# A change to a kernel

A Trainium2 kernel in raw Bass. Each change is traced through the code before it is run; then its result is given, and at the end why.

## The inputs

From the reference program:

~~~python
D_MODEL = 1024
BATCH = 1
SEQ = 1024
DEPTH = 1
RWKV_HEADS = 8
RWKV_HEAD_DIM = 64
RWKV_DIM = RWKV_HEADS * RWKV_HEAD_DIM
DECAY_LORA = 64
ICLR_LORA = 64
GATE_LORA = 128
RWKV_GN_EPS = 64e-5
FOX_HEADS = 8
FOX_HEAD_DIM = 64
FOX_DIM = FOX_HEADS * FOX_HEAD_DIM
Q_BLOCK = 128
SSM_HEADS = 16
SSM_HEAD_DIM = 64
SSM_DIM = SSM_HEADS * SSM_HEAD_DIM
SSM_GROUPS = 2
SSM_STATE = 128
CONV_WIDTH = 4
SSD_CHUNK = 128
SSM_CONV_DIM = SSM_DIM + 2 * SSM_GROUPS * SSM_STATE
NORM_EPS = 1e-5
N_BRANCHES = 3
RWKV_COLS = 3 * RWKV_DIM + DECAY_LORA + ICLR_LORA + GATE_LORA
FOX_COLS = 3 * FOX_DIM + FOX_HEADS
SSM_COLS = SSM_DIM + SSM_CONV_DIM + SSM_HEADS
GATE_COLS = N_BRANCHES * D_MODEL
OFF_FOX = RWKV_COLS
OFF_SSM = OFF_FOX + FOX_COLS
OFF_GATE = OFF_SSM + SSM_COLS
IN_COLS = OFF_GATE + GATE_COLS
N_EXPERTS = 32
N_EXPERT_GROUPS = 4
EXPERTS_PER_GROUP = N_EXPERTS // N_EXPERT_GROUPS
TOP_K = 2
D_EXPERT = 512
DISPATCH_BLOCK = 128
DEEPNORM_ALPHA = (2 * DEPTH) ** 0.25
~~~

The reference program's inputs, by name, type and shape:

~~~text
x: float32 [1, 1024, 1024]
w_in: float32 [1, 1024, 8984]
rwkv_mu: float32 [1, 1792]
rwkv_w0: float32 [1, 512]
rwkv_w_up: float32 [1, 64, 512]
rwkv_a0: float32 [1, 512]
rwkv_a_up: float32 [1, 64, 512]
rwkv_g_up: float32 [1, 128, 512]
rwkv_k_k: float32 [1, 512]
rwkv_k_a: float32 [1, 512]
rwkv_r_k: float32 [1, 512]
rwkv_gn_g: float32 [1, 512]
rwkv_gn_b: float32 [1, 512]
fox_f_bias: float32 [1, 8]
ssm_conv_w: float32 [1, 4, 1536]
ssm_conv_b: float32 [1, 1536]
ssm_dt_bias: float32 [1, 16]
ssm_a_log: float32 [1, 16]
ssm_d: float32 [1, 16]
ssm_norm_g: float32 [1, 1024]
gate_bias: float32 [1, 3, 1024]
w_br_rwkv: float32 [1, 512, 1024]
w_br_fox: float32 [1, 512, 1024]
w_br_ssm: float32 [1, 1024, 1024]
w_out: float32 [1, 1024, 1024]
ln1_g: float32 [1, 1024]
ln1_b: float32 [1, 1024]
router_w: float32 [1024, 32]
router_bias: float32 [32]
exp_w_gate: float32 [1, 32, 1024, 512]
exp_w_up: float32 [1, 32, 1024, 512]
exp_w_down: float32 [1, 32, 512, 1024]
ln2_g: float32 [1, 1024]
ln2_b: float32 [1, 1024]
~~~

## The kernel

This version passes the check below. Parts that the changes do not touch are left out, as marked.

~~~python
from contextlib import ExitStack
import numpy as np
import concourse.bass as bass
from concourse import mybir
F32 = mybir.dt.float32
F32R = mybir.dt.float32r
BF16 = mybir.dt.bfloat16
I32 = mybir.dt.int32
U32 = mybir.dt.uint32
ALU = mybir.AluOpType
ACT = mybir.ActivationFunctionType
AX = mybir.AxisListType
P = 128
D = 1024
T = 1024
KD = D // P
NT = T // P
HALF = 512
RH, HD = 8, 64
RT = RH * HD // P
FH = 8
SH, SG, SN = 16, 2, 128
ST = SH * HD // P
NCONV = 12
TAPS = 4
E, EG, EPG = 32, 4, 8
DE = 512
FF = DE // P
OVER = 15
N_BLOCKS = E + OVER
N_LISTED = N_BLOCKS + N_BLOCKS % 2
# ... lines 32 to 37 left out
T_Z, T_XBC = 22, 30
T_GATE = 42
N_TILES = 66
GATES_IN_SI = [3 * KD - 2, 3 * KD - 1]
GATES_IN_RI, GATES_IN_RC, GATE_IN_FA, GATE_IN_RO = [KD + 5, KD + 6], [KD + 7], KD + 4, KD + 3
GATES_AHEAD = [GATE_IN_RO, GATE_IN_FA] + GATES_IN_RI + GATES_IN_RC
# ... lines 44 to 50 stand in the diff
MATS = {}
_at = 0
for _name, _n in (("ident", P), ("ones", P), ("before", P), ("before_or_at", P), ("head_ones", P), ("experts", E),
                  ("group_of", E), ("slot0", N_LISTED), ("row0", 16), ("over_ids", 16),
                  ("reset", T)):
    MATS[_name] = _at
# ... lines 57 to 59 left out
def constant_matrices():
    m = np.zeros((P, N_MATS), np.float32)
    i, j = np.arange(P)[:, None], np.arange(P)[None, :]
    def put(name, what):
        m[:, MATS[name]:MATS[name] + what.shape[1]] = what
    put("ident", (i == j) * 1.0)
    put("ones", np.ones((P, P)))
# ... lines 67 to 77 left out
class Chain:
    def __init__(self, eng, sem, per_round=0):
        self.eng, self.sem, self.n, self.base, self.per_round = eng, sem, 0, 0, per_round
    def round(self, i):
        assert self.n in (0, self.per_round) or self.base is None, (self.n, self.per_round)
        self.base, self.n = i * self.per_round, 0
    def __call__(self, ins):
        self.n += 1
        ins.then_inc(self.sem, 1)
        self.eng.wait_ge(self.sem, self.base + self.n)
    def done(self):
        assert self.n == self.per_round, (self.n, self.per_round)
class Space:
# ... lines 91 to 102 left out
    def sb(self, name, shape, dt=F32):
        return self.ctx.enter_context(self.nc.sbuf_tensor(f"{self.stage}_sb_{name}", shape, dt))
    def ps(self, name, shape, dt=F32):
        return self.ctx.enter_context(self.nc.psum_tensor(f"{self.stage}_ps_{name}", shape, dt))
    def sem(self, name):
        self.sems.append(self.nc.alloc_semaphore(f"{self.stage}_{name}"))
        return self.sems[-1]
    def block(self):
        return self.nc.Block(no_gpsimd_drain=True)
def wait_apart(eng, sem, value, stood):
    eng.wait_ge(sem, value)
    eng.sem_inc(stood, 1)
def col(k, name, i=0):
    return k.cols[:, bass.ds(i + COLS[name], 1)]
def mat(k, name, n=P, at=0):
    m, at = (k.rwkv_mats, at - RWKV_MATS) if MATS[name] >= RWKV_MATS else (k.mats, at)
    return m[:, MATS[name] + at:MATS[name] + at + n]
# ... lines 120 to 126 left out
def project_parts(nc, out, w, x, halves=(0, 1)):
# ... lines 128 to 133 left out
def split(eng, high, low, full, rounded, count, done, stood):
    eng.sem_inc(stood, 1)
    eng.tensor_copy(high, full).then_inc(rounded, 1)
    wait_apart(eng, rounded, count, stood)
    eng.tensor_tensor(low, full, high, ALU.subtract).then_inc(done, 1)
class SplitWeights:
    def __init__(self, s, used, k):
        self.full = s.sb("w", [P, KD, P])
        self.high, self.low = [k.next_high, s.sb("w_high", [P, KD, P], F32R)], [k.next_low, s.sb("w_low", [P, KD, P], F32R)]
        self.loaded, self.rounded, self.ready, self.stood = (s.sem(n) for n in (
# ... lines 144 to 161 left out
class HalvedWeights:
    HK = KD // 2
    def __init__(self, s, used, k):
        self.full = s.sb("w", [P, self.HK, P])
        self.high, self.low = [k.next_high, s.sb("w_high", [P, KD, P], F32R)], [k.next_low, s.sb("w_low", [P, KD, P], F32R)]
        self.loaded, self.rounded, self.ready, self.stood = (s.sem(n) for n in (
# ... lines 168 to 189 left out
class UnitWeights:
    HK = KD // 2
    def __init__(self, s, used, k):
        self.full = s.sb("w", [P, self.HK, P])
        self.high, self.low = ([t[:, b * self.HK:(b + 1) * self.HK, :] for b in range(2)] for t in (k.next_high, k.next_low))
        self.loaded, self.rounded, self.ready, self.stood = (s.sem(n) for n in (
# ... lines 196 to 209 left out
BLK = 32
PER_HEAD = P // BLK
def rwkv_inputs(nc, k):
    with Space(nc, "ri") as s:
# ... lines 214 to 226 left out
        ps_x, ps_t = s.ps("x", [P, 2, HALF]), s.ps("t", [P, 2, HALF])
        (up_loaded, ch_out, tok_out, v_out, pairs_out, lb_in, inv_out) = (s.sem(n) for n in (
            "up_loaded", "ch_out", "tok_out", "v_out", "pairs_out", "lb_in", "inv_out"))
        (projected, lora_w, lora_a, norm_sum, bonus_sum, pairs_done, turned, v_turned) = (s.sem(n) for n in (
            "projected", "lora_w", "lora_a", "norm_sum", "bonus_sum", "pairs_done", "turned", "v_turned"))
# ... lines 232 to 261 left out
        with s.block() as block:
# ... lines 263 to 410 left out
                        last = nc.tensor.transpose(by_chunk(out)[:, c, :], src(c), mat(k, "ident"))
# ... lines 412 to 641 left out
            def _(dve):
# ... lines 643 to 712 left out
                for j in range(BLK - 1):
                    below, cols = BLK - 1 - j, j + 1
                    shape = [P, 2, below, cols]
# ... lines 716 to 726 left out
def rwkv_chunks(nc, k):
    with Space(nc, "rc") as s:
# ... lines 729 to 735 left out
        x, xt = ([k.room[:, 5 + 2 * n + b, :].rearrange("p (h t) -> p h t", h=RH) for b in range(2)] for n in range(2))
# ... lines 737 to 742 left out
        ps_l = [s.ps(f"l{n}", [P, HALF]) for n in range(2)]
# ... lines 744 to 752 left out
        zeroed, stood, s_summed = [s.sem(f"zeroed{b}") for b in range(2)], s.sem("stood"), s.sem("s_summed")
# ... lines 754 to 772 left out
        with s.block() as block:
# ... lines 774 to 805 left out
            def _(pe):
                mm = nc.tensor.matmul
# ... lines 808 to 871 left out
                def through(back, n):
                    c, b, first = back
                    if n == 0:
# ... lines 875 to 877 left out
                        for h in range(RH):
                            cols = slice(h * HD, h * HD + HD)
# ... lines 880 to 976 left out
            def _(act):
                copy = nc.scalar.copy
# ... lines 979 to 1008 left out
                def keep_gate(c):
# ... lines 1010 to 1013 left out
                    nc.scalar.activation(gate, ps_g[:, :, :].rearrange("p a b -> p (a b)"), ACT.Sigmoid,
                                         bias=col(k, "gate_bias", g)).then_inc(gate_kept, 1)
# ... lines 1016 to 1035 left out
def rwkv_merge(nc, k):
    with Space(nc, "ro") as s:
        g_up = [s.sb(f"g_up{b}", [P, P]) for b in range(2)]
        yc, sq, sd = ([s.sb(f"{n}{b}", [P, T]) for b in range(2)] for n in ("yc", "sq", "sd"))
        yn = s.sb("yn", [P, T])
        eps = s.sb("eps", [P, 1])
        high_o, low_o = (s.sb(f"{n}_o", [P, RT, T], F32R) for n in ("high", "low"))
        w_b = s.sb("w_b", [P, RT, P])
        high_b, low_b = ([s.sb(f"{m}_b{b}", [P, RT, P], F32R) for b in range(2)] for m in ("high", "low"))
# ... lines 1045 to 1063 left out
        with s.block() as block:
# ... lines 1065 to 1190 left out
            def _(dve):
                nc.vector.memset(eps[:, :], RWKV_EPS).then_inc(eps_set, 1)
                link = Chain(dve, last)
                def center(i):
                    dve.wait_ge(summed, i + 1)
                    if i >= 2:
                        dve.wait_ge(sq_ready, i - 1)
                    nc.vector.scalar_tensor_tensor(yc[i % 2][:, :], flat(ps_m[0]), -1.0 / HD, k.rwkv_oT[:, i, :],
                                                   ALU.mult, ALU.add).then_inc(centered, 1)
# ... lines 1200 to 1232 left out
DT_AT, SMALL, LOW_AT = 32, 48, 64
def fox_project(nc, k):
    with Space(nc, "fp") as s:
# ... lines 1236 to 1240 left out
        qk_high, qk_low = ([s.sb(f"qk_{n}{b}", [P, T], F32R) for b in range(2)] for n in ("high", "low"))
        c_high, c_low = (s.sb(f"c_{n}", [FH, T], F32R) for n in ("high", "low"))
        raw, ab, ln, sums = (k.room[0:SMALL, 6 + n, :] for n in range(4))
        fs, ds = slice(0, FH), slice(DT_AT, SMALL)
        carry, dt = k.room[0:SMALL, 4, :], ab[ds, :]
        bias, a_exp = s.sb("bias", [SMALL, 1]), s.sb("a_exp", [SMALL, 1])
        last_row = k.room[:, 5, KD * SMALL:KD * SMALL + P]
        qk_d = k.fox_qk.rearrange("n (t two) d s -> n t (two d) s", two=2)
        ps = [s.ps(f"t{b}", [P, 2, HALF]) for b in range(2)]
# ... lines 1250 to 1255 left out
        rounded, v_ready, small_ready, cums_stored, stood = (s.sem(n) for n in (
# ... lines 1257 to 1267 left out
        with s.block() as block:
# ... lines 1269 to 1344 left out
            def _(act):
                def keep_high(n):
                    act.wait_ge(projected, n + 3)
                    act.wait_ge(stored[n % 2], 32 * (n // 2) + 32)
                    nc.scalar.activation(qk_high[n % 2][:, :], ps[n % 2][:, :, :].rearrange("p a b -> p (a b)"), ACT.Copy,
                                         scale=HD ** -0.5 if n < pairs else 1.0).then_inc(copied, 1)
# ... lines 1351 to 1391 left out
                v.tensor_copy(last_row[:, :], mat(k, "ident")[:, P - 1:P].to_broadcast([P, P])).then_inc(row_ready, 1)
# ... lines 1393 to 1433 left out
def fox_attend(nc, k):
    with Space(nc, "fa") as s:
        PAIRS, LONG, QW = NT // 2, NT // 2, 32
# ... lines 1437 to 1445 left out
        ps_t, ps_u = s.ps("t", [P, NT, P]), s.ps("u", [P, LONG, P])
# ... lines 1447 to 1472 left out
        with s.block() as block:
# ... lines 1474 to 1492 left out
            def _(pe):
# ... lines 1494 to 1496 left out
                mm = nc.tensor.matmul
# ... lines 1498 to 1520 left out
                        t = nc.tensor.transpose(ps_u[:, j, :], p_short[:, j * P:(j + 1) * P], mat(k, "ident"))
# ... lines 1522 to 1527 left out
                        t = nc.tensor.transpose(ps_t[:, j, :], p_long[:, j * P:(j + 1) * P], mat(k, "ident"))
# ... lines 1529 to 1532 left out
                        t = nc.tensor.transpose(ps_t[:, j, :], p_long[:, j * P:(j + 1) * P], mat(k, "ident"))
# ... lines 1534 to 1571 left out
                        m = nc.tensor.transpose(ps_t[:, (i % 2) * 4 + t, :], o[:, i, t * P:(t + 1) * P], mat(k, "ident"))
                    m.then_inc(o_turned, 1)
            @block.scalar
            def _(act):
# ... lines 1576 to 1579 left out
                nc.scalar.activation(gate, ps_t[:, :, :].rearrange("p c t -> p (c t)"), ACT.Sigmoid,
                                     bias=col(k, "gate_bias", GATE_IN_FA)).then_inc(gate_kept, 1)
# ... lines 1582 to 1636 left out
                v.tensor_copy(eye[:, :], mat(k, "ident")).then_inc(consts, 1)
                v.tensor_scalar(far[:, :], mat(k, "before"), NEG, None, ALU.mult).then_inc(consts, 1)
# ... lines 1639 to 1679 left out
def ssm_inputs(nc, k):
    with Space(nc, "si") as s:
        spare = k.mixer_oT.rearrange("p a t -> p (a t)")
        raw = spare[:, 2 * T:3 * T + 8]
        acc = [spare[:, b * T:(b + 1) * T] for b in range(2)]
        out = [s.sb(f"out{b}", [P, T]) for b in range(2)]
        ps = [s.ps(f"t{b}", [P, 2, HALF]) for b in range(2)]
        ps_t = s.ps("turn", [P, NT, P])
        projected, copied, convolved, silu_done, kept, turned, turn_copied = (s.sem(n) for n in (
# ... lines 1689 to 1700 left out
        with s.block() as block:
# ... lines 1702 to 1719 left out
                        m = nc.tensor.transpose(ps_t[:, c, :], out[b][:, c * P:(c + 1) * P], mat(k, "ident"))
# ... lines 1721 to 1738 left out
            def _(act):
# ... lines 1740 to 1762 left out
                nc.scalar.activation(out[0][:, :], ps[0][:, :, :].rearrange("p a b -> p (a b)"), ACT.Sigmoid,
                                     bias=col(k, "gate_bias", GATES_IN_SI[0])).then_inc(gate_kept, 1)
# ... lines 1765 to 1787 left out
            def _(dve):
# ... lines 1789 to 1804 left out
                    link(nc.vector.tensor_scalar(a, raw[:, 8:8 + T], tap(t, 3), col(k, "conv_b", t), ALU.mult, ALU.add))
# ... lines 1806 to 1809 left out
                def scale(t):
# ... lines 1811 to 1827 left out
def ssm_mix(nc, k):
    PAIRS, PER = SH // 2, ST // SG
    with Space(nc, "sm") as s:
# ... lines 1831 to 1835 left out
        eps, started = s.sb("eps", [P, 1]), s.sb("started", [P, NT, SH])
# ... lines 1837 to 1855 left out
        with s.block() as block:
# ... lines 1857 to 1887 left out
            def _(pe):
                mm = nc.tensor.matmul
# ... lines 1890 to 1935 left out
                def sums(g):
# ... lines 1937 to 1961 left out
            def _(act):
# ... lines 1963 to 1990 left out
                def root(g):
# ... lines 1992 to 2037 left out
            def _(dve):
# ... lines 2039 to 2082 left out
                    v.scalar_tensor_tensor(y(i), y(i), col(k, "ssm_d", i), flat(ps_y), ALU.mult, ALU.add).then_inc(y_taken, 1)
# ... lines 2084 to 2090 left out
                def norm(g, lo, hi):
                    dve.wait_ge(inv_done, g + 1)
                    dve.wait_ge(squared, PER * (g + 1))
                    for j in range(lo, hi):
                        t = PER * g + j
                        v.scalar_tensor_tensor(y(t), y(t), col(k, "norm_g", t), acc[:, :], ALU.mult, ALU.mult).then_inc(normed, 1)
# ... lines 2097 to 2122 left out
def merge_branch(nc, k, n, made):
    n_c, at, o = RT, n * RT, k.mixer_oT
    with Space(nc, f"mg{n}") as s:
        w_b = s.sb("w_b", [P, RT, P])
        high_b, low_b = ([s.sb(f"{m}_b{b}", [P, RT, P], F32R) for b in range(2)] for m in ("high", "low"))
# ... lines 2128 to 2250 left out
def merge_ssm(nc, k):
    gates = [k.mixer_oT[:, c, :] for c in range(RT)] + [k.ssm[:, ST + c, :] for c in range(NCONV - ST)]
    with Space(nc, "mg2") as s:
        term = [k.ssm_zs, k.ssm_acc]
        banks = [s.ps(f"g{b}", [P, 2, HALF]) for b in range(4)]
        ps = banks[2:] + banks[:2]
        (used, gate_kept, o_rounded, o_ready, termed, summed, before_in) = (s.sem(m) for m in (
            "used", "gate_kept", "o_rounded", "o_ready", "termed", "summed", "before_in"))
        y_gated, y_squared, squares_summed, root_done, inv_done, normed, eps_set = (s.sem(m) for m in (
            "y_gated", "y_squared", "squares_summed", "root_done", "inv_done", "normed", "eps_set"))
        PER = ST // SG
        last, eps = k.ssm[:, ST - 1, :], s.sb("eps", [P, 1])
# ... lines 2263 to 2272 left out
        with s.block() as block:
            @block.sync
            def _(sp):
# ... lines 2276 to 2278 left out
                for i in range(KD):
# ... lines 2280 to 2290 left out
                    sp.dma_start(w.full[:, :, :], k.w_br[i, :, 2 * RT:2 * RT + ST, :]).then_inc(w.loaded, 16)
# ... lines 2292 to 2299 left out
            def _(pe):
                pe.sem_inc(used, 2)
                for t in range(n_own):
                    if t >= 4:
                        pe.wait_ge(gate_kept, t - 3)
                    if t == 3:
                        pe.wait_ge(root_done, 1)
# ... lines 2307 to 2319 left out
                            nc.tensor.matmul(ps[3][:, half, :], mat(k, "ones"), k.ssm_acc[:, at], start=True, stop=False)
                            m = nc.tensor.matmul(ps[3][:, half, :], mat(k, "ones"), k.ssm_zs[:, at], start=False, stop=True)
                        m.then_inc(squares_summed, 1)
                for i in range(KD):
# ... lines 2324 to 2329 left out
                    for half in range(2):
                        q = slice(half * HALF, (half + 1) * HALF)
                        for c in range(ST):
                            if i == 0:
                                pe.wait_ge(o_ready, half * ST + c + 1)
# ... lines 2335 to 2340 left out
            def _(act):
# ... lines 2342 to 2349 left out
                nc.scalar.activation(k.ssm_acc[:, :], flat(ps[3]), ACT.Ln, bias=eps[:, :], scale=1.0 / (PER * P)
                                     ).then_inc(root_done, 1)
                act.wait_ge(root_done, 1)
                nc.scalar.activation(k.ssm_acc[:, :], k.ssm_acc[:, :], ACT.Exp, scale=-0.5).then_inc(inv_done, 1)
                for i in range(n_own):
# ... lines 2355 to 2357 left out
                    if i == n_own - 2:
                        act.wait_ge(half_left, 1)
                        act.wait_ge(normed, PER)
                        for half in range(2):
                            if half == 1:
                                act.wait_ge(used, n_own + 2)
                            for c in range(ST):
                                nc.scalar.copy(k.x_high[:, c, tokens[half]], k.ssm[:, c, tokens[half]]).then_inc(o_rounded, 1)
                act.wait_ge(k.w_out_in[0], 16)
                act.wait_ge(o_ready, 2 * ST)
                nc.scalar.copy(k.first_w_high, k.w_out_raw[0]).then_inc(first_w_rounded, 1)
                act.wait_ge(k.w_out_in[1], 16)
                nc.scalar.copy(k.second_w_high, k.w_out_raw[1]).then_inc(second_w_rounded, 1)
                act.wait_ge(second_w_rounded, 1)
            @block.vector
            def _(dve):
                nc.vector.memset(eps[:, :], NORM_EPS).then_inc(eps_set, 1)
                nc.vector.scalar_tensor_tensor(last, last, col(k, "ssm_d", ST - 1), flat(k.last_y), ALU.mult, ALU.add).then_inc(taken, 1)
# ... lines 2376 to 2382 left out
                for t in range(PER, ST):
                    nc.vector.scalar_tensor_tensor(k.ssm[:, t, :], k.ssm[:, t, :], col(k, "norm_g", t), k.ssm_acc[:, :],
                                                   ALU.mult, ALU.mult).then_inc(normed, 1)
                dve.wait_ge(normed, PER)
                for half in range(2):
                    for c in range(ST):
                        dve.wait_ge(o_rounded, half * ST + c + 1)
                        nc.vector.tensor_tensor(k.x_low[:, c, tokens[half]], k.ssm[:, c, tokens[half]],
                                                k.x_high[:, c, tokens[half]], ALU.subtract).then_inc(o_ready, 1)
                dve.wait_ge(before_in, 16)
                for i in range(KD - 1):
# ... lines 2394 to 2404 left out
                    if i == 2:
                        dve.wait_ge(first_w_rounded, 1)
                        nc.vector.tensor_tensor(k.first_w_low, k.w_out_raw[0], k.first_w_high, ALU.subtract).then_inc(first_w_ready, 1)
# ... lines 2408 to 2410 left out
                for half, ready in ((0, (half_done, 1)), (1, (used, n_own + KD + 2))):
# ... lines 2412 to 2417 left out
                    if half == 0:
                        dve.wait_ge(summed, KD - 1)
                        dve.wait_ge(last_summed, 1)
                        dve.wait_ge(first_rounded, 1)
                        nc.vector.tensor_tensor(k.first_low, k.merged[:, :, 0:P], k.first_high, ALU.subtract).then_inc(first_ready, 1)
                dve.wait_ge(last_summed, 2)
                dve.wait_ge(first_ready, 1)
def layer_norm(nc, dve, link, r, out, ln, mv, stats, sd, halves, stood, aggregated, wait_root):
    v = nc.vector
# ... lines 2427 to 2438 stand in the diff
    idx_of, cand, sel, oh1, oh2 = (t[:, lo:hi, :] for t in (*grids, k.sel, *k.chosen))
    best, first, second, g_one, g_best = (t[:, 0:n_t * EG] for t in rows)
    def first_of_max(values, index, n, width, one_hot, value):
        shape = [P, n, width]
        link(v.tensor_reduce(value, values, AX.X, ALU.max))
        link(tt(one_hot, values, value.unsqueeze(2).to_broadcast(shape), ALU.is_lt))
        link(v.scalar_tensor_tensor(one_hot, one_hot, float(P), index, ALU.mult, ALU.add))
        link(v.tensor_reduce(first[:, 0:n], one_hot, AX.X, ALU.min))
        link(tt(one_hot, index, first[:, 0:n].unsqueeze(2).to_broadcast(shape), ALU.is_equal))
# ... lines 2448 to 2451 left out
    link(tt(sel, k.aff[:, lo:hi, :], bias[:, :].unsqueeze(1).to_broadcast([P, n_t, E]), ALU.add))
    first_of_max(by_group(sel), by_group(idx_of), n_t * EG, EPG, by_group(oh1), best)
    link(v.scalar_tensor_tensor(cand, oh1, NEG, sel, ALU.mult, ALU.add))
    first_of_max(by_group(cand), by_group(idx_of), n_t * EG, EPG, by_group(oh2), second)
    link(tt(second, second, best, ALU.add))
    first_of_max(by_tile(second), idx_of[:, :, 0:EG], n_t, EG, by_tile(g_one), g_best[:, 0:n_t])
    of_group = g_one.unsqueeze(2).to_broadcast([P, n_t * EG, EPG])
    link(tt(by_group(oh1), by_group(oh1), of_group, ALU.mult))
    link(tt(by_group(oh2), by_group(oh2), of_group, ALU.mult))
def out_project(nc, k):
    with Space(nc, "op") as s:
        w_raw = k.w_out_raw
        w_high = [k.first_w_high, k.second_w_high] + [s.sb(f"w_high{n}", [P, 2, D], F32R)[:, :, :] for n in (2, 3)]
        w_low = [k.first_w_low] + [s.sb(f"w_low{n}", [P, 2, D], F32R)[:, :, :] for n in (1, 2, 3)]
        high, low = ([first, s.sb(f"{n}1", [P, KD, P], F32R)] for n, first in (("high", k.first_high), ("low", k.first_low)))
        r = [s.sb(f"r{b}", [P, D]) for b in range(2)]
        x1 = [s.sb(f"x1{b}", [P, D]) for b in range(2)]
# ... lines 2469 to 2479 stand in the diff
        x_in = [s.sem(f"x_in{b}") for b in range(2)]
        stored = [s.sem(f"stored{b}") for b in range(2)]
        w_in = k.w_out_in
        w_rounded, w_ready, high_ready, low_ready = (s.sem(n) for n in ("w_rounded", "w_ready", "high_ready", "low_ready"))
        (ln_in, router_in, projected, mixed, aggregated, root_done, x1_ready, turned, turn_copied,
         logits_done, logits_copied, aff_ready, eps_set, last, halves, stood) = (s.sem(n) for n in (
             "ln_in", "router_in", "projected", "mixed", "aggregated", "root_done", "x1_ready", "turned",
             "turn_copied", "logits_done", "logits_copied", "aff_ready", "eps_set", "last",
# ... lines 2488 to 2493 stand in the diff
                    body(2 * i + b, b)
        with s.block() as block:
            @block.sync
            def _(sp):
                for b in range(2):
                    sp.sem_inc(stored[b], 16)
                for n in range(2):
                    sp.dma_start(ln[:, n, :], k.ln1[n:n + 1, :].partition_broadcast(P)).then_inc(ln_in, 16)
                sp.dma_start(w_r[:, :, :], k.router_w).then_inc(router_in, 16)
                sp.dma_start(b_r[:, :], k.router_b.partition_broadcast(P)).then_inc(router_in, 16)
                def load(t, b):
                    sp.dma_start(r[b][:, :], x_rows[bass.ds(t, 1)].rearrange("a p d -> (a p) d")).then_inc(x_in[b], 16)
                def store(t, b):
                    sp.wait_ge(x1_ready, t + 3)
                    sp.dma_start(x1_rows[bass.ds(t, 1)].rearrange("a p d -> (a p) d"), x1[b][:, :]).then_inc(stored[b], 16)
                load(0, 0)
                load(1, 1)
# ... lines 2511 to 2516 stand in the diff
                for b in range(2):
                    sp.wait_ge(stored[b], 16 + 8 * NT)
            @block.gpsimd
            def _(pool):
                def round_off(t, b):
                    pool.wait_ge(projected, t + 1)
                    nc.gpsimd.tensor_copy(high[b][:, :, :], k.merged[:, :, bass.ts(t, P)]).then_inc(high_ready, 1)
                pool.sem_inc(high_ready, 1)
                round_off(1, 1)
                with pool.Fori(1, NT // 2) as i:
# ... lines 2527 to 2529 left out
            def _(pe):
                mm = nc.tensor.matmul
                pe.sem_inc(projected, 2)
                def part(b, h, d):
                    at = slice(h * HALF, (h + 1) * HALF)
                    return times(nc, ps[b][:, h, :], (high[b][:, d, :], low[b][:, d, :]),
                                 (w_high[d // 2][:, d % 2, at], w_low[d // 2][:, d % 2, at]), d == 0, d == KD - 1)
# ... lines 2537 to 2544 left out
                def mix(t, b, halves=(0, 1)):
                    if halves[0] == 0:
                        pe.wait_ge(low_ready, t + 1)
                        pe.wait_ge(mixed, t + 1)
                    for h in halves:
                        for d in range(KD):
                            m = part(b, h, d)
# ... lines 2552 to 2572 stand in the diff
                        turn(2 * i + b - 1, 1 - b)
                        logits(2 * i + b - 2, b)
                mix(NT - 2, 0)
                turn(NT - 3, 1)
                logits(NT - 4, 0)
                logits(NT - 3, 1)
                mix(NT - 1, 1, (0,))
# ... lines 2580 to 2588 stand in the diff
            def _(act):
                act.sem_inc(turn_copied, 2)
                act.sem_inc(logits_copied, 2)
                act.sem_inc(logits_done, 2)
                act.wait_ge(eps_set, 1)
                for n in range(2, KD // 2):
                    act.wait_ge(w_in[n], 16)
# ... lines 2596 to 2616 stand in the diff
                        out_of_psum(2 * i + b - 1, 1 - b)
                        keep_logits(2 * i + b - 2, b)
                out_of_psum(NT - 3, 1)
# ... lines 2620 to 2636 stand in the diff
            def _(dve):
                v = nc.vector
                v.memset(eps[:, :], LN_EPS).then_inc(eps_set, 1)
                dve.sem_inc(mixed, 2)
                dve.sem_inc(x1_ready, 2)
                dve.sem_inc(turned, 2)
                def rest(t, b):
                    dve.wait_ge(high_ready, t + 1)
                    dve.wait_ge(projected, t + 1)
                    v.tensor_tensor(low[b][:, :, :], k.merged[:, :, bass.ts(t, P)], high[b][:, :, :], ALU.subtract
                                    ).then_inc(low_ready, 1)
                dve.sem_inc(low_ready, 1)
                for n in range(1, KD // 2):
                    if n == KD // 2 - 1:
                        rest(1, 1)
# ... lines 2652 to 2657 stand in the diff
                    link.base = t * 3
                    dve.wait_ge(x_in[b], (t - b) * 8 + 16)
                    dve.wait_ge(projected, t + 3)
                    v.scalar_tensor_tensor(r[b][:, :], r[b][:, :], ALPHA, ps[b][:, :, :].rearrange("p a b -> p (a b)"),
                                           ALU.mult, ALU.add).then_inc(mixed, 1)
# ... lines 2663 to 2682 stand in the diff
def route(nc, k):
    with Space(nc, "rt") as s:
        def grid(name):
            return s.sb(name, [P, NT, E])
        eq, pos = (grid(n) for n in ("eq", "pos"))
        oh1, oh2 = k.chosen
        filled = s.sb("filled", [P, E, NT - 1])
        both, upto, before, again = (s.sb(n, [P, E * NT]) for n in ("both", "upto", "before", "again"))
# ... lines 2691 to 2701 left out
        ps_idle, IDLE_PRODUCTS = s.ps("idle", [P, HALF]), 6
# ... lines 2703 to 2705 left out
        with s.block() as block:
            @block.vector
            def _(dve):
                v, link = nc.vector, Chain(dve, last)
# ... lines 2710 to 2715 left out
                tt(before[:, :], upto[:, :], both[:, :], ALU.subtract).then_inc(picked, 1)
# ... lines 2717 to 2719 left out
                link(v.tensor_tensor_scan(iota[:, :], mat(k, "ones"), mat(k, "ones"), -1.0, ALU.mult, ALU.add))
                dve.wait_ge(counted, 1)
                more = [P, E, NT - 1]
                link(tt(filled[:, :, :], ps_count[:, 0:E].unsqueeze(2).to_broadcast(more),
                        mat(k, "slot0", NT - 1, 1).unsqueeze(1).to_broadcast(more), ALU.is_gt))
                link(v.tensor_reduce(over[:, :], filled[:, :, :], AX.X, ALU.add))
                link(v.tensor_tensor_scan(over_end[:, :], one_e[:, :], over[:, :], 0.0, ALU.mult, ALU.add))
                link(tt(over_slot[:, :], over_end[:, :], over[:, :], ALU.subtract))
                link(ts(over_slot[:, :], over_slot[:, :], float(P), float((E - 1) * P), ALU.mult, ALU.add))
                link(tt(over_slot[:, :], over_slot[:, :], mat(k, "slot0", E), ALU.subtract))
                dve.wait_ge(ranked, 1)
                link(ts(pos[:, :, :], ps_rank[:, :, :], float(P), None, ALU.is_ge))
                link(tt(pos[:, :, :], pos[:, :, :], over_slot[:, :].unsqueeze(1).to_broadcast([P, NT, E]), ALU.mult))
# ... lines 2733 to 2741 left out
                shape = [P, NT, N_LISTED]
                for j in range(2):
# ... lines 2744 to 2746 left out
                    tt(at_place[:, j], iota[:, :].unsqueeze(1).to_broadcast([P, NT, P]),
                       place[:, :, j:j + 1].to_broadcast([P, NT, P]), ALU.is_equal).then_inc(listed, 1)
# ... lines 2749 to 2756 left out
            def _(pe):
                mm = nc.tensor.matmul
                pe.wait_ge(picked, 2)
                mm(ps_count[:, 0:E], mat(k, "ones"), by_tile[1][:, NT - 1, :], start=True, stop=True).then_inc(counted, 1)
                mm(ps_rank[:, :, :], mat(k, "before"), by_tile[0], start=True, stop=False)
                pe.wait_ge(picked, 3)
                mm(ps_rank[:, :, :], mat(k, "ones"), by_tile[2], start=False, stop=True).then_inc(ranked, 1)
# ... lines 2764 to 2783 left out
            def _(act):
# ... lines 2785 to 2787 left out
                for part in range(2):
                    for h in range(2):
                        act.wait_ge(k.landing[part][h], 16)
                        nc.scalar.copy(part_half(k.high[part], h), part_half(k.landed[part], h)).then_inc(high_done, 1)
# ... lines 2792 to 2804 left out
def experts(nc, k):
    with Space(nc, "ex") as s:
        high, low = k.high, [s.sb(f"low{n}", [P, KD * DE], F32R) for n in range(3)]
        xb = k.xb
        gate, h = s.sb("gate", [P, DE]), s.sb("h", [P, DE])
        xt = [[s.sb(f"xt{b}{i}", [P, KD, P], F32R) for i in range(2)] for b in range(2)]
# ... lines 2811 to 2817 left out
        of_choice, both = [s.sb(f"of_choice{n}", [P, NT]) for n in range(2)], s.sb("both", [P, NT])
        affinity, summed, shared, over_last = (s.sem(n) for n in ("affinity", "summed", "shared", "over_last"))
# ... lines 2820 to 2892 left out
                        m = nc.tensor.transpose(ps_x[:, c, :], xb[b][:, c::KD], mat(k, "ident"))
# ... lines 2894 to 2910 left out
                        m = nc.tensor.transpose(ps_h[:, c, :], h[:, c::FF], mat(k, "ident"))
# ... lines 2912 to 3085 left out
def overflow_experts(nc, k):
    with Space(nc, "ov") as s:
        w_g, w_u, w_d = s.sb("w_g", [P, KD, DE]), s.sb("w_u", [P, KD, DE]), s.sb("w_d", [P, FF, D])
        xb, idx, row, w_idx = k.xb[0], s.sb("idx", [P, 1], U32), s.sb("row", [P, 1], U32), s.sb("w_idx", [P, 1], U32)
        xt, gate, h, ht = s.sb("xt", [P, KD, P]), s.sb("gate", [P, DE]), s.sb("h", [P, DE]), s.sb("ht", [P, FF, P])
# ... lines 3091 to 3109 left out
        with s.block() as block:
# ... lines 3111 to 3128 left out
            def _(pe):
                mm = nc.tensor.matmul
# ... lines 3131 to 3133 left out
                        m = nc.tensor.transpose(ps_x[:, c, :], xb[:, c::KD], mat(k, "ident"))
# ... lines 3135 to 3142 left out
                        m = nc.tensor.transpose(ps_h[:, c, :], h[:, c::FF], mat(k, "ident"))
# ... lines 3144 to 3170 left out
def combine(nc, k):
    with Space(nc, "cb") as s:
        x1 = [k.landed[n][:, :].rearrange("p (t d) -> p t d", d=D) for n in X1_LANDED]
        ln = k.landed[LAST_DOWN][:, :].rearrange("p (t d) -> p t d", d=D)
# ... lines 3175 to 3177 left out
        total, less, spread, sd = ([s.sb(f"{n}{b}", [P, 1]) for b in range(2)] for n in ("total", "less", "spread", "sd"))
        eps = s.sb("eps", [P, 1])
        ps = [s.ps(f"t{b}", [P, 2, HALF]) for b in range(2)]
        stored = [s.sem(f"stored{b}") for b in range(2)]
        y_in = [s.sem(f"y_in{t}") for t in range(NT)]
        (weights_ready, weighted, summed, mean_ready, squared, root_done, inv_ready, scaled, normed, eps_set) = (s.sem(n) for n in (
            "weights_ready", "weighted", "summed", "mean_ready", "squared", "root_done", "inv_ready", "scaled", "normed", "eps_set"))
        out_rows = k.out.rearrange("a (n p) d -> (a n) p d", p=P)
        IDLE_PRODUCTS = 16
        with s.block() as block:
# ... lines 3188 to 3212 left out
            def _(act):
# ... lines 3214 to 3222 left out
                for t in range(NT):
                    b = t % 2
                    act.wait_ge(mean_ready, t + 1)
                    if t >= 2:
                        act.wait_ge(root_done, t - 1)
# ... lines 3228 to 3232 left out
                    nc.scalar.activation(sd[b][:, :], spread[b][:, :], ACT.Sqrt, bias=eps[:, :], scale=1.0 / D
                                         ).then_inc(root_done, 1)
# ... lines 3235 to 3237 left out
            def _(dve):
                v = nc.vector
                v.memset(eps[:, :], LN_EPS).then_inc(eps_set, 1)
# ... lines 3241 to 3250 left out
                def norm(t):
                    b = t % 2
                    dve.wait_ge(squared, t + 1)
                    v.scalar_tensor_tensor(r[b][:, :], r[b][:, :], less[b][:, :], ln[:, 0, :], ALU.add, ALU.mult
                                           ).then_inc(scaled, 1)
                    dve.wait_ge(root_done, t + 1)
                    v.reciprocal(sd[b][:, :], sd[b][:, :]).then_inc(inv_ready, 1)
                    dve.wait_ge(inv_ready, t + 1)
                    dve.wait_ge(scaled, t + 1)
                    if t >= 2:
                        dve.wait_ge(stored[b], 16 * (t // 2))
                    v.scalar_tensor_tensor(res[b][:, :], r[b][:, :], sd[b][:, :], ln[:, 1, :], ALU.mult, ALU.add
                                           ).then_inc(normed, 1)
# ... lines 3264 to 3281 left out
def trunk(nc, aps, stages=None):
    k = Trunk(aps)
    Space.held = []
    with ExitStack() as ctx:
        def sb(name, shape, dt=F32):
            return ctx.enter_context(nc.sbuf_tensor(name, shape, dt))
        k.mats = sb("mats", [P, RWKV_MATS])
        k.cols = sb("cols", [P, N_COLS])
        k.aff, k.sel = sb("aff", [P, NT, E]), sb("sel", [P, NT, E])
# ... lines 3291 to 3296 left out
        room = early.enter_context(nc.sbuf_tensor("room", [P, NCONV - SG, T], F32))
# ... lines 3298 to 3313 left out
        with ExitStack() as mixers:
            def mixer_sb(name, shape, dt=F32):
                return mixers.enter_context(nc.sbuf_tensor(name, shape, dt))
            k.mixer_oT = k.rwkv_oT = k.fox_oT = early.enter_context(
                nc.sbuf_tensor("mixer_oT", [P, RT, T], F32, side="right"))[:, :, :]
# ... lines 3319 to 3336 left out
            k.ssm = ssm_life.enter_context(nc.sbuf_tensor("ssm", [P, NCONV, T], F32, side="right"))
# ... lines 3338 to 3344 left out
            def over_ssm(name, shape, dt=F32):
                return early.enter_context(nc.sbuf_tensor(name, shape, dt, side="right"))[:, :, :]
            over_ssm("ssm_gates", [P, NCONV - ST, T])
# ... lines 3348 to 3354 left out
        with ExitStack() as landing:
            k.xb = [landing.enter_context(nc.sbuf_tensor(f"xb{n}", [P, D], F32)) for n in range(2)]
            k.landed = [landing.enter_context(nc.sbuf_tensor(f"landed{n}", [P, KD * DE], F32)) for n in range(3)]
            k.high = [landing.enter_context(nc.sbuf_tensor(f"high{n}", [P, KD * DE], F32R)) for n in range(3)]
            k.landing = [[landing.enter_context(nc.semaphore(f"landing{n}{h}")) for h in range(2)] for n in range(3)]
# ... lines 3360 to 3363 left out
def lay_out(inputs):
# ... lines 3365 to 3368 left out
    main = np.concatenate([w_in[:, :fox], w_in[:, fox:fox + 1024], w_in[:, ssm:ssm + 1024 + 1536], w_in[:, gate:]], axis=1)
    def tiles(w):
        kk, n = w.shape
        return np.ascontiguousarray(w.reshape(kk // P, P, n // P, P).transpose(2, 1, 0, 3))
    def rows(w):
        return np.ascontiguousarray(w.reshape(w.shape[0] // P, P, w.shape[1]).transpose(1, 0, 2))
    def per_channel(v):
        return v.reshape(-1, P).T
    cols = np.concatenate([
        per_channel(a["rwkv_mu"][0]), per_channel(a["rwkv_w0"][0]), per_channel(a["rwkv_a0"][0]),
# ... lines 3379 to 3385 stand in the diff
        "mats_d": constant_matrices(),
        "cols_d": np.ascontiguousarray(cols),
        "w_tiles": tiles(main),
        "w_fox_v": rows(w_in[:, fox + 1024:fox + 1536]),
        "w_small": rows(np.concatenate([w_in[:, fox + 1536:fox + 1544], np.zeros((D, 24), np.float32),
                                        w_in[:, gate - SH:gate]], axis=1)),
# ... lines 3392 to 3395 left out
        "w_br": np.concatenate([tiles(a["w_br_rwkv"][0]), tiles(a["w_br_fox"][0]), tiles(a["w_br_ssm"][0])], axis=2),
        "w_out": rows(a["w_out"][0]),
        "ln1": np.concatenate([a["ln1_g"], a["ln1_b"]]), "ln2": np.concatenate([a["ln2_g"], a["ln2_b"]]),
# ... lines 3399 to 3402 left out
def kernel(**inputs):
# ... lines 3404 to 3407 left out
    aps = {n: nc.dram_tensor(n, v.shape, mybir.dt.from_np(v.dtype), kind="ExternalInput").ap() for n, v in arrays.items()}
# ... lines 3409 to 3412 left out
~~~

## The check

Each version is built for the chip and then run in the instruction-level simulator with its race detector on. The run must end, and the outputs must be finite and agree with the reference within bounds. A version can fail by a data race, a semaphore race, a deadlock, NaN or inf, wrong values, a read of memory that it has not written, or a refusal by the build. The simulator fills memory that was never written with NaN and refuses most reads of bytes that still belong to an earlier tile. The race detector takes semaphore waits and drains, with what follows from them, as order. Queue order serves between TensorE's matmuls and transposes, except in the row-tile case below; on another engine it does not order a compute instruction's write after an earlier compute instruction's read, whatever the distance. It also counts as data races, when nothing orders them, two engines on one PSUM bank and 32-partition quadrant, reads included; two matmuls from different row tiles of one tiling mode into one bank and quadrant; and two Pool instructions in which different Q7 cores both read or both write the same 16 partitions, the cores being counted from each operand's start partition. A wait on an engine's compute instruction covers its earlier compute instructions. Most reads of SBUF or PSUM bytes last written under another tensor's name are refused, padding included.

## Change 1, to the kernel above

~~~diff
--- before.py
+++ after.py
@@ -44,7 +44,8 @@
 COLS = {}
 _at = 0
 for _name, _n in (("mu", 14), ("w0", RT), ("a0", RT), ("k_k", RT), ("k_a", RT), ("r_k", RT), ("gn_g", RT), ("gn_b", RT),
-                  ("conv_w", TAPS * NCONV), ("conv_b", NCONV), ("ssm_d", ST), ("norm_g", ST), ("gate_bias", 3 * KD)):
+                  ("conv_w", TAPS * NCONV), ("conv_b", NCONV), ("ssm_d", ST), ("norm_g", ST), ("gate_bias", 3 * KD),
+                  ("ln1_g", KD), ("ln1_b", KD)):
     COLS[_name] = _at
     _at += _n
 N_COLS = _at
@@ -2427,12 +2428,12 @@
     link(v.bn_stats(stats[:, 0, :], r[:, 0:HALF]))
     v.bn_stats(stats[:, 1, :], r[:, HALF:D]).then_inc(halves, 1)
     wait_apart(dve, halves, aggregated[2], stood)
-    v.bn_aggr(mv[:, :], stats[:, :, :]).then_inc(*aggregated[:2])
+    v.bn_aggr(mv, stats[:, :, :]).then_inc(*aggregated[:2])
     dve.wait_ge(aggregated[0], aggregated[2])
-    link(v.scalar_tensor_tensor(r[:, :], r[:, :], mv[:, 0:1], ln[:, 0, :], ALU.subtract, ALU.mult))
+    link(v.scalar_tensor_tensor(out, r[:, :], mv[:, 0:1], ln[:, 0, :], ALU.subtract, ALU.mult))
     wait_root()
-    link(v.reciprocal(sd[:, :], sd[:, :]))
-    return v.scalar_tensor_tensor(out, r[:, :], sd[:, :], ln[:, 1, :], ALU.mult, ALU.add)
+    link(v.reciprocal(sd, sd))
+    return v.scalar_tensor_tensor(out, out, sd, ln[:, 1, :], ALU.mult, ALU.add)
 def choose_experts(nc, k, link, bias, grids, rows, lo, hi):
     v, n_t = nc.vector, hi - lo
     tt = v.tensor_tensor
@@ -2469,11 +2470,15 @@
         ln = s.sb("ln", [P, 2, D])
         w_r, b_r = s.sb("w_r", [P, KD, E]), s.sb("b_r", [P, E])
         xt = [s.sb(f"xt{b}", [P, KD, P]) for b in range(2)]
-        stats, mv, sd, eps = s.sb("stats", [P, 2, 6]), s.sb("mv", [P, 2]), s.sb("sd", [P, 1]), s.sb("eps", [P, 1])
+        stats, mv, sd, eps = s.sb("stats", [P, 2, 6]), s.sb("mv", [P, NT, 2]), s.sb("sd", [P, NT]), s.sb("eps", [P, 1])
+        w_g, w_b, w_sums, raw = (s.sb("w_g", [P, KD, E]), s.sb("w_b", [P, KD, E]), s.sb("w_sums", [P, 2, E]),
+                                 s.sb("raw", [P, NT, E]))
+        w_scaled, sums_done, sums_kept, centering, centered = (s.sem(n) for n in (
+            "w_scaled", "sums_done", "sums_kept", "centering", "centered"))
         warm, table_in = s.sb("warm", [P, 1]), s.sem("table_in")
         grids = [s.sb(n, [P, NT, E]) for n in ("idx_of", "cand")]
         rows = [s.sb(n, [P, NT * EG]) for n in ("best", "first", "second", "g_one", "g_best")]
-        picks, IDLE_PRODUCTS = s.sem("picks"), 18
+        picks = s.sem("picks")
         ps = [s.ps(f"t{b}", [P, 2, HALF]) for b in range(2)]
         ps_t = s.ps("turn", [P, KD, P])
         ps_l = [s.ps(f"l{b}", [P, HALF]) for b in range(2)]
@@ -2488,6 +2493,8 @@
              "halves", "stood"))
         x_rows = k.x.rearrange("a (n p) d -> (a n) p d", p=P)
         x1_rows = k.x1_d.rearrange("(n p) d -> n p d", p=P)
+        def of_tile(grid, t):
+            return grid[:, bass.ds(t, 1), :].rearrange("p a e -> p (a e)")
         def tiles(eng, body):
             with eng.Fori(0, NT // 2) as i:
                 for b in range(2):
@@ -2511,6 +2518,7 @@
                 with sp.Fori(0, NT // 2 - 1) as i:
                     for b in range(2):
                         store(2 * i + b, b)
+                        sp.wait_ge(turned, 2 * i + b + 3)
                         load(2 * i + b + 2, b)
                 for b in range(2):
                     store(NT - 2 + b, b)
@@ -2552,21 +2560,26 @@
                     if halves[-1] == 1:
                         m.then_inc(projected, 1)
                 def turn(t, b):
-                    pe.wait_ge(x1_ready, t + 3)
+                    pe.wait_ge(mixed, t + 3)
                     pe.wait_ge(turn_copied, t + 2)
                     for c in range(KD):
-                        m = nc.tensor.transpose(ps_t[:, c, :], x1[b][:, c * P:(c + 1) * P], mat(k, "ident"))
+                        m = nc.tensor.transpose(ps_t[:, c, :], r[b][:, c * P:(c + 1) * P], mat(k, "ident"))
                     m.then_inc(turned, 1)
                 def logits(t, b):
                     pe.wait_ge(turn_copied, t + 3)
                     pe.wait_ge(logits_copied, t + 1)
                     for c in range(KD):
-                        m = mm(ps_l[b][:, 0:E], xt[b][:, c, :], w_r[:, c, :], start=(c == 0), stop=(c == KD - 1))
+                        m = mm(ps_l[b][:, 0:E], xt[b][:, c, :], w_g[:, c, :], start=(c == 0), stop=(c == KD - 1))
                     m.then_inc(logits_done, 1)
                 first_mix()
                 mix(1, 1)
                 turn(0, 0)
-                pe.wait_ge(router_in, 32)
+                pe.wait_ge(w_scaled, 2)
+                for n, scaled in enumerate((w_g, w_b)):
+                    for c in range(KD):
+                        m = mm(ps_l[0][:, (n + 1) * E:(n + 2) * E], mat(k, "ones"), scaled[:, c, :], start=(c == 0),
+                               stop=(c == KD - 1))
+                m.then_inc(sums_done, 1)
                 with pe.Fori(1, NT // 2 - 1) as i:
                     for b in range(2):
                         mix(2 * i + b, b)
@@ -2580,9 +2593,6 @@
                 turn(NT - 2, 0)
                 mix(NT - 1, 1, (1,))
                 logits(NT - 2, 0)
-                pe.wait_ge(mixed, NT + 1)
-                for n in range(IDLE_PRODUCTS):
-                    mm(ps[0][:, n % 2, :], high[1][:, n % KD, :], w_high[n % 4][:, 0, 0:HALF], start=True, stop=True)
                 turn(NT - 1, 1)
                 logits(NT - 1, 1)
             @block.scalar
@@ -2596,21 +2606,23 @@
                     nc.scalar.copy(w_high[n], w_raw[n]).then_inc(w_rounded, 1)
                 def root(t):
                     act.wait_ge(aggregated, t + 1)
-                    nc.scalar.activation(sd[:, :], mv[:, 1:2], ACT.Sqrt, bias=eps[:, :]).then_inc(root_done, 1)
+                    nc.scalar.activation(sd[:, bass.ds(t, 1)], of_tile(mv, t)[:, 1:2], ACT.Sqrt, bias=eps[:, :]
+                                         ).then_inc(root_done, 1)
                 def out_of_psum(t, b):
                     act.wait_ge(turned, t + 3)
                     act.wait_ge(logits_done, t + 1)
                     nc.scalar.copy(xt[b][:, :, :], ps_t[:, :, :]).then_inc(turn_copied, 1)
                 def keep_logits(t, b):
                     act.wait_ge(logits_done, t + 3)
-                    nc.scalar.copy(k.aff[:, bass.ds(t, 1), :].rearrange("p a e -> p (a e)"), ps_l[b][:, 0:E]
-                                   ).then_inc(logits_copied, 1)
+                    nc.scalar.copy(of_tile(raw, t), ps_l[b][:, 0:E]).then_inc(logits_copied, 1)
                 root(0)
                 root(1)
                 out_of_psum(0, 0)
-                def affinity(t, b):
-                    act.wait_ge(logits_done, t + 3)
-                    nc.scalar.activation(k.aff[:, t, :], ps_l[b][:, 0:E], ACT.Sigmoid).then_inc(aff_ready, 1)
+                act.wait_ge(sums_done, 1)
+                nc.scalar.copy(w_sums[:, :, :].rearrange("p n e -> p (n e)"), ps_l[0][:, E:3 * E]).then_inc(sums_kept, 1)
+                def affinity(t):
+                    act.wait_ge(centered, t - (NT - 2) + 2)
+                    nc.scalar.activation(k.aff[:, t, :], k.aff[:, t, :], ACT.Sigmoid, scale=-1.0).then_inc(aff_ready, 1)
                 with act.Fori(1, NT // 2 - 1) as i:
                     for b in range(2):
                         root(2 * i + b)
@@ -2620,17 +2632,17 @@
                 root(NT - 2)
                 keep_logits(NT - 4, 0)
                 keep_logits(NT - 3, 1)
-                act.wait_ge(logits_copied, NT)
-                nc.scalar.activation(k.aff[:, 0:NT - 2, :], k.aff[:, 0:NT - 2, :], ACT.Sigmoid).then_inc(aff_ready, 1)
+                act.wait_ge(centered, 1)
+                nc.scalar.activation(k.aff[:, 0:NT - 2, :], k.aff[:, 0:NT - 2, :], ACT.Sigmoid, scale=-1.0).then_inc(aff_ready, 1)
                 nc.scalar.activation(warm[:, :], eps[:, :], ACT.Sqrt).then_inc(table_in, 1)
                 out_of_psum(NT - 2, 0)
+                out_of_psum(NT - 1, 1)
                 root(NT - 1)
                 act.wait_ge(root_done, NT)
                 act.wait_ge(table_in, 1)
                 nc.scalar.activation(warm[:, :], eps[:, :], ACT.Sigmoid).then_inc(table_in, 1)
-                affinity(NT - 2, 0)
-                out_of_psum(NT - 1, 1)
-                affinity(NT - 1, 1)
+                affinity(NT - 2)
+                affinity(NT - 1)
                 act.wait_ge(aff_ready, 3)
                 act.wait_ge(table_in, 2)
             @block.vector
@@ -2652,6 +2664,10 @@
                     if n >= 2:
                         dve.wait_ge(w_rounded, n - 1)
                     v.tensor_tensor(w_low[n], w_raw[n], w_high[n], ALU.subtract).then_inc(w_ready, 1)
+                dve.wait_ge(router_in, 32)
+                for n, (scaled, name) in enumerate(((w_g, "ln1_g"), (w_b, "ln1_b"))):
+                    v.tensor_tensor(scaled[:, :, :], w_r[:, :, :], k.cols[:, COLS[name]:COLS[name] + KD].unsqueeze(2).to_broadcast(
+                        [P, KD, E]), ALU.mult).then_inc(w_scaled, 1)
                 dve.wait_ge(ln_in, 32)
                 def norm(t, b):
                     link = Chain(dve, last)
@@ -2663,20 +2679,37 @@
                     dve.wait_ge(mixed, t + 3)
                     dve.wait_ge(stored[b], (t - b) * 8 + 16)
                     dve.wait_ge(turned, t + 1)
-                    layer_norm(nc, dve, link, r[b], x1[b][:, :], ln, mv, stats, sd, halves, stood, (aggregated, 1, t + 1),
+                    layer_norm(nc, dve, link, r[b], x1[b][:, :], ln, of_tile(mv, t), stats, sd[:, bass.ds(t, 1)], halves, stood, (aggregated, 1, t + 1),
                                lambda: dve.wait_ge(root_done, t + 1)).then_inc(x1_ready, 1)
-                with dve.Fori(0, NT // 2 - 1) as i:
-                    for b in range(2):
-                        norm(2 * i + b, b)
-                        rest(2 * i + b + 2, b)
+                for t in range(NT - 2):
+                    norm(t, t % 2)
+                    rest(t + 2, t % 2)
                 picking = Chain(dve, picks)
                 experts = mat(k, "experts", E).unsqueeze(1).to_broadcast([P, NT, E])
                 picking(v.tensor_copy(grids[0][:, :, :], experts))
                 norm(NT - 2, 0)
-                dve.wait_ge(router_in, 32)
+                center = Chain(dve, centering)
+                n_t = NT - 2
+                shape = [P, n_t, E]
+                aff, mean, root = k.aff[:, 0:n_t, :], mv[:, 0:n_t, 0:1].to_broadcast(shape), sd[:, 0:n_t].unsqueeze(2).to_broadcast(shape)
+                sums = [w_sums[:, n, :].unsqueeze(1).to_broadcast(shape) for n in range(2)]
+                dve.wait_ge(sums_kept, 1)
+                center(v.tensor_tensor(aff, sums[0], mean, ALU.mult))
+                dve.wait_ge(logits_copied, NT)
+                center(v.tensor_tensor(aff, aff, raw[:, 0:n_t, :], ALU.subtract))
+                center(v.tensor_tensor(aff, aff, root, ALU.mult))
+                v.tensor_tensor(aff, aff, sums[1], ALU.subtract).then_inc(centered, 1)
+                def center_last(t, b):
+                    dve.wait_ge(logits_done, t + 3)
+                    center(v.scalar_tensor_tensor(k.aff[:, t, :], w_sums[:, 0, :], mv[:, t, 0:1], ps_l[b][:, 0:E],
+                                                  ALU.mult, ALU.subtract))
+                    v.scalar_tensor_tensor(k.aff[:, t, :], k.aff[:, t, :], sd[:, t:t + 1], w_sums[:, 1, :],
+                                           ALU.mult, ALU.subtract).then_inc(centered, 1)
                 dve.wait_ge(aff_ready, 1)
                 choose_experts(nc, k, picking, b_r, grids, rows, 0, NT - 2)
                 norm(NT - 1, 1)
+                center_last(NT - 2, 0)
+                center_last(NT - 1, 1)
                 dve.wait_ge(aff_ready, 3)
                 choose_experts(nc, k, picking, b_r, grids, rows, NT - 2, NT)
 UNUSED = 2 * T
@@ -3379,7 +3412,7 @@
         per_channel(a["rwkv_k_k"][0]), per_channel(a["rwkv_k_a"][0]), per_channel(a["rwkv_r_k"][0]),
         per_channel(a["rwkv_gn_g"][0]), per_channel(a["rwkv_gn_b"][0]), per_channel(a["ssm_conv_w"][0]),
         per_channel(a["ssm_conv_b"][0]), per_channel(np.repeat(a["ssm_d"][0], HD)), per_channel(a["ssm_norm_g"][0]),
-        per_channel(a["gate_bias"][0])], axis=1)
+        per_channel(a["gate_bias"][0]), per_channel(a["ln1_g"][0]), per_channel(a["ln1_b"][0])], axis=1)
     return {
         "x": a["x"],
         "x_t": np.ascontiguousarray(a["x"][0].T.reshape(KD, P, T)),
~~~

### Trace

1. The diff in order.
- `COLS` gains `ln1_g`, `ln1_b` (KD columns each); `lay_out` appends both.
- `layer_norm` writes the centred product to `out` instead of `r`; `mv` and `sd` are passed as views.
- `out_project`: `mv` is [P,8,2], `sd` [P,8]; new `w_g`, `w_b`, `w_sums`, `raw` and semaphores `w_scaled`, `sums_done`, `sums_kept`, `centering`, `centered`. `IDLE_PRODUCTS` and its products go.
- SP: `load` waits on `turned`.
- PE: `turn` reads `r[b]` after `mixed`; `logits` uses `w_g`; 16 column-sum products go into `ps_l[0][:, E:3*E]`.
- ACT: `root` and `keep_logits` are re-aimed; a copy of the column sums is added; the affinities take scale -1.
- DVE: scaled weights are made, the loop is unrolled, centring is added.

2. Columns. `gate_bias` is followed by `ln1_g`, `ln1_b` both in `COLS` and in the concatenation. `per_channel` of 1024 values gives [128, 8], entry [p, c] = channel c*128+p, which matches `w_r[:, c, :]` if the router rows are laid out by c*128+p. The transposes take `r[b][:, c * P:(c + 1) * P]`, the same channel order. The line laying out `router_w` is left out, but the old matmul paired the same slices.

3. Algebra. logit = rstd*(sum(r*g*w) - mean*sum(g*w)) + sum(b*w). `aff` becomes (sum_g*mean - raw)*root - sum_b, which is minus the logit, and `scale=-1.0` restores the sign. `center_last` gives the same by two `scalar_tensor_tensor`s. `root` there is `sd` after `reciprocal`, so rstd. The values are right. The ones-matmul sums over partitions and puts the result in every row, as `w_sums` needs.

4. `r[b]` lifetime: can SP reload it while PE still turns it? `turned` starts at 2, and turn(t) brings it to t+3. `sp.wait_ge(turned, 2 * i + b + 3)` before load(t+2) therefore covers turn(t). The DVE reads of `r` precede x1_ready t+3, which `store` waits for. The DVE no longer writes `r` after `mixed`, so the PE and DVE both only read it.

5. `x1[b]` now takes a write in the first pass. norm(t) has waited `stored[b]` first, and `link` separates the in-place second pass. Chain count per norm: the first bn_stats, the centring, the reciprocal, which is 3, agreeing with `link.base = t * 3`.

6. `sd` and `mv` by tile: root(t) waits `aggregated` t+1, the reciprocal waits `root_done` t+1. Later tiles use other columns. Centring reads columns 0 to 5 after norm(6) on the DVE, whose chained waits cover the earlier reciprocals; `center_last` for tile 7 follows norm(7), whose reciprocal is chained too.

7. Deadlock at the end: ACT now does out_of_psum(7) before root(7). out_of_psum(7) needs turned 10, thus turn(7), which needs mixed 10 and turn_copied 9. mixed 10 comes from the first compute of norm(7), ahead of its wait for root_done 8. norm(7) follows the choice over the first six tiles, which needs aff_ready 1, which needs centered 1. centered needs logits_copied 8 = 2 + 6, given by keep_logits(5), before that wait on ACT. out_of_psum(7) also needs logits_done 8, thus logits(5), which PE issues before. No cycle.

8. Start order: `sums_done` needs w_scaled 2, which the DVE gives before norm(0); PE reaches the sums after turn(0), which needs mixed 3 from norm(0). ACT waits sums_done after out_of_psum(0). No cycle there either.

9. The column sums lie in the bank of `ps_l[0]`: 512 fp32 columns fill exactly one 2 KiB bank, on 128 partitions. Columns 32 to 95 hold sums, columns 0 to 31 the logits of even tiles. Two accumulation groups run one after the other, and a later `start` clears bits only, so the data stays. The Trainium skill's PSUM page says that a collision is by bank and quadrant, not by address, so disjoint columns give no protection.

10. Question: is the ACT copy `nc.scalar.copy(w_sums..., ps_l[0][:, E:3 * E])` ordered against the next PE write of that bank, logits(0, 0)? ACT issues root(0), root(1), out_of_psum(0), then this copy. out_of_psum(0) takes turn_copied from 2 to 3; the copy increments only `sums_kept`.

PE after the sums, trip i=1, b=0: mix(2, 0), turn(1, 1), logits(0, 0).
- mix(2) waits low_ready 3 and mixed 3. low_ready 3 comes from rest(2) on the DVE, behind high_ready and projected; mixed 3 from norm(0). Neither needs the copy.
- turn(1) waits mixed 4 (norm(1), before its root) and `turn_copied, t + 2` = 3.
- logits(0) waits `turn_copied, t + 3` = 3 and `logits_copied, t + 1` = 1, the latter already met by the initial 2.

Value 3 is out_of_psum(0), which stands before the copy on ACT. A wait covers an instruction's earlier ones, not a later one.

11. Other possible closures: `sums_kept` is waited for only by `dve.wait_ge(sums_kept, 1)` after norm(6), far later. turn_copied 4, which would cover the copy, is first needed by turn(2) and logits(1), in the next half-trip. DVE norms 0 and 1 wait for root_done 1 and 2, both before the copy. So PE's logits(0) matmuls write bank `ps_l[0]` in all four quadrants while the ACT copy may read it, with nothing between. In time, PE still has to run eight transposes of turn(1) after turn_copied 3, while the copy is one short ACT instruction; timing may separate them, but no wait does.

12. Remaining places. `ps_l[0]` read by `center_last(6)` on the DVE waits logits_done 9; logits(7) goes to `ps_l[1]`, and its own reader waits 10. The removed idle products carried `pe.wait_ge(mixed, NT + 1)`; turn(7) waits mixed 10, which covers it. `raw` is written by ACT before the centring reads it. `w_g` and `w_b` are written on the DVE and waited for by w_scaled 2. The extra SBUF is about 3.4 KiB per partition; the total cannot be formed from the printed lines.

13. Forecast: the values and the waits hold elsewhere. The fault is an ACT read and a PE write of the same PSUM bank and quadrants, unordered on every schedule, which the detector counts as a data race.

Verdict before the run: it fails with a data race (chance of passing: 10 in 100).

### Result

The version failed with a data race.

~~~text
PsumBankConflict: PSUM bank conflict (core 0): PE WRITE(op_ps_l0) and the earlier Activation READ(op_ps_l0) both use PSUM bank 6, partitions 0-31, and nothing orders them: the earlier instruction is Activation instruction #640 and engine PE is only synchronized with Activation instructions through #639.
Prior Instruction I-13911 : ACT TensorCopy wait:S[op_sums_done]>=1 out=[dt.float32@op_sb_w_sums_set:[[64, 128], [1, 64]]] in=[dt.float32@op_ps_l0_set+32:[[512, 128], [1, 64]]]  update:S[op_sums_kept]++1
Current Instruction I-13641 :  PE Matmult wait:S[op_logits_copied]>=R[PE_tmp_13638] out=[dt.float32@op_ps_l0_set:[[512, 128], [1, 32]]] in=[dt.float32@op_sb_w_g_set:[[256, 128], [1, 32]], dt.float32@op_sb_xt0_set:[[1024, 128], [1, 128]]] start_tensor_calc=True stop_tensor_calc=False tile_size=(128, 128) tile_position=(0, 0) 
~~~

## Trying a fix

Steps 10 and 11 found it: Activation instruction #640 reads `op_ps_l0`, while `turn_copied` 3 orders PE only through #639, `out_of_psum(0, 0)`. The repair can put the copy under a count that PE awaits before `logits(0, 0)`; placing it ahead of that increment needs no new wait.

~~~diff
--- before.py
+++ after.py
@@ -2618,7 +2618,7 @@
                 root(0)
                 root(1)
-                out_of_psum(0, 0)
                 act.wait_ge(sums_done, 1)
                 nc.scalar.copy(w_sums[:, :, :].rearrange("p n e -> p (n e)"), ps_l[0][:, E:3 * E]).then_inc(sums_kept, 1)
+                out_of_psum(0, 0)
                 def affinity(t):
                     act.wait_ge(centered, t - (NT - 2) + 2)
~~~

`logits(0, 0)` waits for `turn_copied` 3, now given by an Activation instruction behind the column-sum copy, so the bank read is covered. The new risk is a cycle: the copy needs `sums_done`, but PE issues the sums after `turn(0, 0)`, which needs only `turn_copied` 2, already present, and `w_scaled` 2 comes before the norms. No count or space changes. A hidden fault in the rounding of the expert choice or the tail remains possible. Chance of passing: 87 in 100.

The patched version passed the check.

The run confirms that the moved copy is ordered before `logits(0, 0)` and that no cycle or second fault shows; the patched version was not run on a chip. The patch cures the fault. It gives up the overlap of `out_of_psum(0, 0)` with the column sums. The forecast's "which needs only `turn_copied` 2" is false: `turn(0, 0)` also waits for `mixed` 3, which norm(0) gives ahead of its root wait.

## Why change 1 failed

The deciding rule, that two engines on one PSUM bank and quadrant need an order even at different columns, stands in the Trainium skill's PSUM page and in the check. Before the change, ACT read `ps_l[0]` in `keep_logits` or `affinity`, and PE's next products into that bank waited through `logits_copied` for the former. On a chip the same page reports an error status and mostly wrong data for such an overlap.

The trace in hindsight. The forecast before the first run was right. Steps 10 and 11 decided it, and step 9 supplied the rule on banks.

Step 4's "The DVE no longer writes `r` after `mixed`, so the PE and DVE both only read it" holds, and step 5's "the first bn_stats, the centring, the reciprocal, which is 3" is sound.

Step 2 rested on the left-out layout of `router_w`, and step 12's space total could not be formed from the printed lines; the patched version, which keeps both the layout and the tensors, settles them for the simulator. It likewise settles the deadlock question of step 7.

To carry over. When a change adds a read of a PSUM bank that another engine writes again later in a shared quadrant, find the semaphore value that the later writer waits for and check that it is given by that read, by a compute instruction or a drain after it on the reading engine, or by an instruction of any engine that stands behind a wait for one of these (or, on the reading engine, behind such a drain), since disjoint columns of the bank do not help.
